# Rescheduling of the MoE row selection, selection-matrix transpose and result add-back across PE and ScalarE

A Trainium2 kernel in raw Bass, reviewed for correctness before it was run.

## The reference

~~~python
import jax, jax.numpy as jnp
from jax import lax
import numpy as np
D_MODEL = 1024
BATCH = 1
SEQ = 256
DEPTH = 2
N_A_LAYERS = DEPTH // 2
N_B_LAYERS = DEPTH - N_A_LAYERS
N_DENSE = (DEPTH + 1) // 2
N_MOE = DEPTH // 2
D_RNN = D_MODEL
RNN_BLOCKS = 8
RNN_BLOCK_W = D_RNN // RNN_BLOCKS
CONV_W = 4
LRU_C = 8.0
HEAD_DIM = 64
N_Q_HEADS = D_MODEL // HEAD_DIM
N_KV_HEADS = 4
GROUP = N_Q_HEADS // N_KV_HEADS
WINDOW = 128
BLOCK = 128
ROPE_THETA = 10000.0
D_FF = 3 * D_MODEL
N_EXPERTS = 8
TOP_K = 2
D_FF_EXPERT = 7 * D_MODEL // 2
EPS = 1e-6
F32 = jnp.float32
kernel_name = "hybrid_rglru_yoco_swa_sink_moe"
def rms_norm(x, g):
    x32 = x.astype(F32)
    y = x32 * lax.rsqrt(jnp.mean(x32 * x32, axis=-1, keepdims=True) + EPS)
    return (y * g.astype(F32)).astype(x.dtype)
def modulate(x, g, shift, scale):
    return rms_norm(x, g) * (1 + scale[:, None, :]) + shift[:, None, :]
def rope_tables(positions, dtype):
    inv = ROPE_THETA ** (-jnp.arange(0, HEAD_DIM, 2, dtype=F32) / HEAD_DIM)
    ang = positions.astype(F32)[..., None] * inv
    return jnp.cos(ang)[:, :, None, :].astype(dtype), jnp.sin(ang)[:, :, None, :].astype(dtype)
def rotary(x, cos, sin):
    x1, x2 = jnp.split(x, 2, axis=-1)
    return jnp.concatenate([x1 * cos - x2 * sin, x2 * cos + x1 * sin], axis=-1)
def rglru_mixer(h, w_in, conv_w, conv_b, gx_w, gx_b, ga_w, ga_b, lam, w_out):
    bsz, seq, _ = h.shape
    xb, yb = jnp.split(h @ w_in, 2, axis=-1)
    xp = jnp.pad(xb, ((0, 0), (CONV_W - 1, 0), (0, 0)))
    xc = conv_b + xp[:, 0:seq] * conv_w[0]
    for k in range(1, CONV_W):
        xc = xc + xp[:, k:k + seq] * conv_w[k]
    xblk = xc.reshape(bsz, seq, RNN_BLOCKS, RNN_BLOCK_W)
    r_gate = jax.nn.sigmoid((jnp.einsum('bsnc,ncd->bsnd', xblk, ga_w).reshape(bsz, seq, D_RNN) + ga_b).astype(F32))
    i_gate = jax.nn.sigmoid((jnp.einsum('bsnc,ncd->bsnd', xblk, gx_w).reshape(bsz, seq, D_RNN) + gx_b).astype(F32))
    log_a = -LRU_C * r_gate * jax.nn.softplus(-lam.astype(F32))
    a = jnp.exp(log_a)
    b = jnp.sqrt(-jnp.expm1(2.0 * log_a)) * (i_gate * xc.astype(F32))
    def combine(left, right):
        a1, b1 = left
        a2, b2 = right
        return a1 * a2, a2 * b1 + b2
    _, hs = lax.associative_scan(combine, (a, b), axis=1)
    return (hs.astype(h.dtype) * jax.nn.gelu(yb)) @ w_out
def band_mask(nblk):
    n = jnp.arange(nblk)[:, None, None]
    i = jnp.arange(BLOCK)[None, :, None]
    j = jnp.arange(2 * BLOCK)[None, None, :]
    s = n * BLOCK - BLOCK + j
    d = n * BLOCK + i - s
    return (d >= 0) & (d < WINDOW) & (s >= 0)
def shared_kv(x, c_act, kv_norm, kv_ada_w, kv_ada_b, w_kv, k_norm, cos, sin):
    bsz, seq, _ = x.shape
    shift, scale = jnp.split(c_act @ kv_ada_w + kv_ada_b, 2, axis=-1)
    h = modulate(x, kv_norm, shift, scale)
    k, v = jnp.split(h @ w_kv, 2, axis=-1)
    k = k.reshape(bsz, seq, N_KV_HEADS, HEAD_DIM)
    v = v.reshape(bsz, seq, N_KV_HEADS, HEAD_DIM)
    k = rotary(rms_norm(k, k_norm), cos, sin)
    nblk = seq // BLOCK
    def to_windows(t):
        tb = t.reshape(bsz, nblk, BLOCK, N_KV_HEADS, HEAD_DIM).transpose(1, 0, 2, 3, 4)
        prev = jnp.concatenate([jnp.zeros_like(tb[:1]), tb[:-1]], axis=0)
        return jnp.concatenate([prev, tb], axis=2)
    return to_windows(k), to_windows(v)
def swa_sink_attention(h, w_q, q_norm, sinks, w_o, k_win, v_win, mask, cos, sin):
    bsz, seq, _ = h.shape
    nblk = seq // BLOCK
    q = (h @ w_q).reshape(bsz, seq, N_Q_HEADS, HEAD_DIM)
    q = rotary(rms_norm(q, q_norm), cos, sin)
    qb = q.reshape(bsz, nblk, BLOCK, N_KV_HEADS, GROUP, HEAD_DIM).transpose(1, 0, 2, 3, 4, 5)
    sink = sinks.astype(F32).reshape(N_KV_HEADS, GROUP)
    scale = HEAD_DIM ** -0.5
    def block_attn(args):
        qi, ki, vi, mi = args
        s = jnp.einsum('bqkgd,bskd->bkgqs', qi, ki).astype(F32) * scale
        s = jnp.where(mi[None, None, None], s, -jnp.inf)
        sink_col = jnp.broadcast_to(sink[None, :, :, None, None], s.shape[:-1] + (1,))
        p = jax.nn.softmax(jnp.concatenate([s, sink_col], axis=-1), axis=-1)[..., :-1]
        return jnp.einsum('bkgqs,bskd->bqkgd', p.astype(vi.dtype), vi)
    o = lax.map(block_attn, (qb, k_win, v_win, mask))
    o = o.transpose(1, 0, 2, 3, 4, 5).reshape(bsz, seq, N_Q_HEADS * HEAD_DIM)
    return o @ w_o
def swiglu(h, w_gu, w_down):
    g, u = jnp.split(h @ w_gu, 2, axis=-1)
    return (jax.nn.silu(g) * u) @ w_down
def moe_swiglu(h, w_router, w_gu, w_down):
    bsz, seq, d = h.shape
    t = h.reshape(-1, d)
    logits = (t @ w_router).astype(F32)
    top_v, top_i = lax.top_k(logits, TOP_K)
    top_w = jax.nn.softmax(top_v, axis=-1)
    gates = jnp.sum(jax.nn.one_hot(top_i, N_EXPERTS, dtype=F32) * top_w[..., None], axis=1)
    out = jnp.zeros_like(t)
    for e in range(N_EXPERTS):
        out = out + gates[:, e:e + 1].astype(t.dtype) * swiglu(t, w_gu[e], w_down[e])
    return out.reshape(bsz, seq, d)
def setup_inputs(seed: int = 0) -> dict:
    key = jax.random.key(seed)
    ks = iter(jax.random.split(key, 40))
    nrm = lambda shape, s: jax.random.normal(next(ks), shape, F32) * s
    gain = lambda shape: 1.0 + 0.05 * jax.random.normal(next(ks), shape, F32)
    D = D_MODEL
    x = nrm((BATCH, SEQ, D), 1.0)
    c = nrm((BATCH, D), 1.0)
    offs = jax.random.randint(next(ks), (BATCH, 1), 0, 1024, dtype=jnp.int32)
    positions = (offs + jnp.arange(SEQ, dtype=jnp.int32)[None, :]).astype(jnp.int32)
    ada_w = nrm((DEPTH, D, 6 * D), 0.1 * D ** -0.5)
    ada_b = nrm((DEPTH, 6 * D), 0.02)
    mix_norm = gain((DEPTH, D))
    ffn_norm = gain((DEPTH, D))
    a_w_in = nrm((N_A_LAYERS, D, 2 * D_RNN), D ** -0.5)
    a_conv_w = nrm((N_A_LAYERS, CONV_W, D_RNN), CONV_W ** -0.5)
    a_conv_b = nrm((N_A_LAYERS, D_RNN), 0.02)
    a_gx_w = nrm((N_A_LAYERS, RNN_BLOCKS, RNN_BLOCK_W, RNN_BLOCK_W), RNN_BLOCK_W ** -0.5)
    a_gx_b = nrm((N_A_LAYERS, D_RNN), 0.02)
    a_ga_w = nrm((N_A_LAYERS, RNN_BLOCKS, RNN_BLOCK_W, RNN_BLOCK_W), RNN_BLOCK_W ** -0.5)
    a_ga_b = nrm((N_A_LAYERS, D_RNN), 0.02)
    u = jax.random.uniform(next(ks), (N_A_LAYERS, D_RNN), F32, 0.9, 0.999)
    sig = u ** (1.0 / LRU_C)
    a_lambda = jnp.log(sig) - jnp.log1p(-sig)
    a_w_out = nrm((N_A_LAYERS, D_RNN, D), D_RNN ** -0.5)
    kv_norm = gain((D,))
    kv_ada_w = nrm((D, 2 * D), 0.1 * D ** -0.5)
    kv_ada_b = nrm((2 * D,), 0.02)
    w_kv = nrm((D, 2 * N_KV_HEADS * HEAD_DIM), D ** -0.5)
    k_norm = gain((HEAD_DIM,))
    b_w_q = nrm((N_B_LAYERS, D, N_Q_HEADS * HEAD_DIM), D ** -0.5)
    b_q_norm = gain((N_B_LAYERS, HEAD_DIM))
    b_sinks = nrm((N_B_LAYERS, N_Q_HEADS), 1.0)
    b_w_o = nrm((N_B_LAYERS, N_Q_HEADS * HEAD_DIM, D), (N_Q_HEADS * HEAD_DIM) ** -0.5)
    f_w_gu = nrm((N_DENSE, D, 2 * D_FF), D ** -0.5)
    f_w_down = nrm((N_DENSE, D_FF, D), D_FF ** -0.5)
    m_router = nrm((N_MOE, D, N_EXPERTS), D ** -0.5)
    m_w_gu = nrm((N_MOE, N_EXPERTS, D, 2 * D_FF_EXPERT), D ** -0.5)
    m_w_down = nrm((N_MOE, N_EXPERTS, D_FF_EXPERT, D), D_FF_EXPERT ** -0.5)
    return {"x": x, "c": c, "positions": positions, "ada_w": ada_w, "ada_b": ada_b,
            "mix_norm": mix_norm, "ffn_norm": ffn_norm, "a_w_in": a_w_in, "a_conv_w": a_conv_w,
            "a_conv_b": a_conv_b, "a_gx_w": a_gx_w, "a_gx_b": a_gx_b, "a_ga_w": a_ga_w,
            "a_ga_b": a_ga_b, "a_lambda": a_lambda, "a_w_out": a_w_out, "kv_norm": kv_norm,
            "kv_ada_w": kv_ada_w, "kv_ada_b": kv_ada_b, "w_kv": w_kv, "k_norm": k_norm,
            "b_w_q": b_w_q, "b_q_norm": b_q_norm, "b_sinks": b_sinks, "b_w_o": b_w_o,
            "f_w_gu": f_w_gu, "f_w_down": f_w_down, "m_router": m_router, "m_w_gu": m_w_gu,
            "m_w_down": m_w_down}
def reference(x, c, positions, ada_w, ada_b, mix_norm, ffn_norm, a_w_in, a_conv_w, a_conv_b,
              a_gx_w, a_gx_b, a_ga_w, a_ga_b, a_lambda, a_w_out, kv_norm, kv_ada_w, kv_ada_b,
              w_kv, k_norm, b_w_q, b_q_norm, b_sinks, b_w_o, f_w_gu, f_w_down, m_router,
              m_w_gu, m_w_down):
    cos, sin = rope_tables(positions, x.dtype)
    c_act = jax.nn.silu(c)
    mask = band_mask(x.shape[1] // BLOCK)
    k_win = None
    v_win = None
    for l in range(DEPTH):
        mod = c_act @ ada_w[l] + ada_b[l]
        sh1, sc1, g1, sh2, sc2, g2 = jnp.split(mod, 6, axis=-1)
        if l < N_A_LAYERS:
            h = modulate(x, mix_norm[l], sh1, sc1)
            y = rglru_mixer(h, a_w_in[l], a_conv_w[l], a_conv_b[l], a_gx_w[l], a_gx_b[l],
                            a_ga_w[l], a_ga_b[l], a_lambda[l], a_w_out[l])
        else:
            if l == N_A_LAYERS:
                k_win, v_win = shared_kv(x, c_act, kv_norm, kv_ada_w, kv_ada_b, w_kv, k_norm, cos, sin)
            bi = l - N_A_LAYERS
            h = modulate(x, mix_norm[l], sh1, sc1)
            y = swa_sink_attention(h, b_w_q[bi], b_q_norm[bi], b_sinks[bi], b_w_o[bi],
                                   k_win, v_win, mask, cos, sin)
        x = x + (1 + g1[:, None, :]) * y
        h = modulate(x, ffn_norm[l], sh2, sc2)
        if l % 2 == 0:
            y = swiglu(h, f_w_gu[l // 2], f_w_down[l // 2])
        else:
            y = moe_swiglu(h, m_router[l // 2], m_w_gu[l // 2], m_w_down[l // 2])
        x = x + (1 + g2[:, None, :]) * y
    return x
_drawn_inputs = setup_inputs
def setup_inputs(seed=0):
    import zlib
    import numpy as np
    out = dict(_drawn_inputs(seed))
    spreads = {}
    factors = {'a_gx_b': 4.029, 'a_ga_b': 19.016, 'b_sinks': 21.918, 'k_norm': 3.33, 'b_q_norm': 8.0}
    for name, (base, spread) in spreads.items():
        noise = np.random.default_rng([zlib.crc32(name.encode()), seed]).standard_normal(out[name].shape)
        drawn = base * np.exp(spread * noise) if base else spread * noise
        out[name] = __import__('jax').numpy.asarray(drawn.astype(out[name].dtype))
    for name, factor in factors.items():
        out[name] = (out[name] * factor).astype(out[name].dtype)
    return out
~~~

## The kernel before

This version passed the check below.

Parts that the change does not touch are left out, as marked.

~~~python
import math
from contextlib import ExitStack
import concourse.bass as bass
from concourse import mybir
F32 = mybir.dt.float32
I32 = mybir.dt.int32
F32R = mybir.dt.float32r
BF16 = mybir.dt.bfloat16
ALU = mybir.AluOpType
ACT = mybir.ActivationFunctionType
AX = mybir.AxisListType
P = 128
D = 1024
SEQ = 256
KC = D // P
NB = SEQ // P
D_FF = 3 * D
FE = 7 * D // 2
E = 8
HD = 64
NH = D // HD
NKV = 4
EPS = 1e-6
LRU_C = 8.0
CAP = 96
NBLK = -(-SEQ // CAP)
RING = 7
WB = 4
SLOT = 4096
UC = 512
PAIRS_DENSE = D_FF // (2 * P)
TB = 32
TBLKS = CAP // TB
SW = FE // 2
SUPERS = FE // SW
ROWS = SW // P
SEG = SW // 4
PER_SET = 8
UNITS = 3 * SUPERS * PER_SET
SLOTS = 18
JOB_SLOTS = 16
FIRST = 0
SORTED = E - 1
SLOT_RANK = (0, 3, 4, 1, 5, 6, 2)
FEW = 3
CAP_FEW = 64
BLOCKS = [TBLKS] + [2 if r < FEW else TBLKS for r in SLOT_RANK]
ROW_TURN = 3
ROW_PICK = 4
ADD_STEP = 3
NEG = -1e30
TWO_PI = (6.28125, 0.0019350051879882812, 3.019916050561733e-07)
class Signal:
    def __init__(self, sem):
        self.sem, self.n = sem, 0
    def up(self, ins):
        ins.then_inc(self.sem, 1)
        self.n += 1
def build(nc, x, c, positions, inv_freq, ada_w, ada_b, mix_norm, ffn_norm, a_w_in, a_conv_w, a_conv_b,
          a_gx_w, a_gx_b, a_ga_w, a_ga_b, a_lambda, a_w_out, kv_norm, kv_ada_w, kv_ada_b, w_kv,
          k_norm, b_w_q, b_q_norm, b_sinks, b_w_o, f_w_gu, f_w_down, m_router, m_w_gu, m_w_down, out):
    ctx = ExitStack()
    with ctx:
        def sb(name, shape, dt=F32):
            return ctx.enter_context(nc.sbuf_tensor(name, shape, dt))
        def sem(name):
            return ctx.enter_context(nc.semaphore(name))
        ring_all = sb("ring", [P, RING * SLOT])
        ring = [ring_all[:, i * SLOT:(i + 1) * SLOT] for i in range(RING)]
        xT = sb("xT", [P, KC, SEQ])
        A = sb("A", [P, KC, SEQ])
        cols = sb("cols", [P, 224])
        mod = sb("mod", [P, 112])
        aff = sb("aff", [P, 40])
        gate1 = sb("gate1", [P, 32])
        cact = sb("cact", [P, 8])
        lru = sb("lru", [P, 8, 8])
# ... lines 78 to 116 left out
        psum = ctx.enter_context(nc.psum_tensor("psum", [P, 8, 512], F32))
        bank = [psum[:, i, :] for i in range(8)]
        with ExitStack() as region:
            def shared(name, shape, dt=F32):
                return region.enter_context(nc.sbuf_tensor(name, shape, dt))
            H = shared("H", [P, KC, SEQ])
            G = shared("G", [P, KC, SEQ])
            B = shared("B", [P, KC, SEQ])
            C = shared("C", [P, KC, SEQ])
# ... lines 126 to 140 left out
        with ExitStack() as region:
# ... lines 142 to 149 left out
            ring_more = shared("ring_more", [P, 2 * SW])
            pick = shared("pick", [P, NB, E, CAP])
        ada_acc = lambda v: (sqb if v % 4 < 2 else qw)[:, v % 2, :]
        cpad = dup[:, 0:32 * KC].rearrange("p (k m) -> p k m", k=KC)
# ... lines 154 to 162 left out
        PT = flat(G)[:, 0:12 * P].rearrange("p (b n) -> p b n", b=4)
        htok = A[:, :, :].rearrange("p k n -> p (k n)").rearrange("p (b n) -> p b n", b=NB)
        xin = Dd[:, :, :].rearrange("p k n -> p (k n)").rearrange("p (b n) -> p b n", b=NB)
        rt_aff = H[:, 0, 0:KC * E].rearrange("p (k e) -> p k e", k=KC)
# ... lines 167 to 173 left out
        selg = rms[:, 0:NB * CAP].rearrange("p (b n) -> p b n", b=NB)
        selT = rstd[0:CAP, :]
        back = silu[:, :, :].rearrange("p b n -> p (b n)")
        square = lambda i: rt[:, 0:7, :, :].rearrange("p a b e -> p (a b e)")[
# ... lines 178 to 181 left out
        CA_BIAS, CA_MIX = 0, 112
        CB = P
        CB_FFN, CB_KVN, CB_CONVW, CB_CONVB, CB_GXB, CB_GAB, CB_LAM, CB_C = (
            CB, CB + 16, CB + 24, CB + 56, CB + 64, CB + 72, CB + 80, CB + 88)
        NB_ROWS = 96
# ... lines 187 to 277 left out
        turn_mm = sem("turn_mm")
        turn_set = sem("turn_set")
        add_mm = sem("add_mm")
        added = sem("added")
        cpad_ready = sem("cpad_ready")
# ... lines 283 to 286 left out
        g2_done = sem("g2_done")
        rows_mm = sem("rows_mm")
        xe_scaled = sem("xe_scaled")
        y_moved = sem("y_moved")
        y_ready = sem("y_ready")
        y_plain = sem("y_plain")
        sel_ready = sem("sel_ready")
# ... lines 294 to 299 left out
        silu_ready = sem("silu_ready")
        hs_ready = sem("hs_ready")
        hT_ready = sem("hT_ready")
        back_mm = sem("back_mm")
# ... lines 304 to 307 left out
        def moe_part(gu, down, kind, t, c):
            if kind == "d":
                rows_of = down[SW * t:SW * t + SW, :].rearrange("(p i) n -> p (i n)", p=P)
                return rows_of[:, SW * c:SW * c + SW]
            c0 = SW * t + (FE if kind == "u" else 0)
            return gu[c * P:(c + 1) * P, c0:c0 + SW]
        def job_raw(slot):
            return ring_all[:, SW * slot:SW * slot + SW]
        def job_pair(gu, down, kind, t, c, i):
            at = SW * (i % JOB_SLOTS)
            dst = ring_all[:, at:at + 2 * SW]
            if kind == "d":
                rows_of = down[SW * t:SW * t + SW, :].rearrange("(p i) n -> p (i n)", p=P)
                return dst, rows_of[:, SW * c:SW * c + 2 * SW]
            c0 = SW * t + (FE if kind == "u" else 0)
            return (dst.rearrange("p (k n) -> p k n", k=2),
# ... lines 324 to 337 left out
        def unit(name, parts, used_by):
            name_of[name] = len(units)
            units.append(parts)
            last_use.append(used_by)
        def task_end(T):
            return acc_full[T % 2], ACC_FULL_AT[T]
        ACC_FULL_AT = {T: T // 2 + 1 for T in range(10)}
        ADA_IN_DENSE = 15
        ADA_ROWS = 4
        TURNED = range(10, 26)
# ... lines 348 to 351 left out
        def moe_order(experts):
            prev = None
            for e in range(experts):
                for t in range(SUPERS):
                    yield "g", e, t
                    yield "u", e, t
# ... lines 358 to 372 left out
        DSTEPS = len(dense_steps)
# ... lines 374 to 392 left out
        ADA_LATE = [v for v in range(10, 10 + ADA_IN_DENSE) if ada_turn_at_step.get(v, DSTEPS) >= DSTEPS]
# ... lines 394 to 456 left out
        ACC_FREE_AT = {T: T // 2 + 1 for T in range(6)}
# ... lines 458 to 499 left out
        CONSTS = 15 + SORTED
# ... lines 501 to 506 left out
        ROWS_ON_SP = 5
        block = ctx.enter_context(nc.Block())
        @block.sync
        def _(sp):
# ... lines 511 to 543 left out
            for p, (n, i) in enumerate(pieces):
                cols_of_i = slice(512 * i, 512 * i + 512)
                sp.wait_ge(added, len(pieces) * (E - 1) + p + 1)
                sp.dma_start(out[0][n * P:(n + 1) * P, cols_of_i], acc[:, n, cols_of_i]).then_inc(out_set, 16)
            sp.wait_ge(out_set, 16 * len(pieces))
            def job(j, e, blk=0):
                gu = m_w_gu[0][bass.ds(e, 1)].rearrange("o r n -> (o r) n")
# ... lines 551 to 567 left out
        def _(pool):
# ... lines 569 to 583 left out
            do(nc.gpsimd.memset(mask[:, :], 0.0))
            for i, (sign, op) in enumerate(((1, ALU.is_ge), (-1, ALU.is_gt), (1, ALU.is_ge))):
                m = mask[:, i * P:(i + 1) * P]
                do(nc.gpsimd.affine_select(out=m, in_=m, compare_op=op, fill=NEG, base=0,
# ... lines 588 to 594 left out
            for e in range(E):
                for n in range(NB):
                    nc.gpsimd.tensor_scalar(pick[:, n, e, :], iota[:, 0:CAP], listed[:, n, e:e + 1], None,
                                            ALU.is_equal).then_inc(pick_ready, 1)
        @block.scalar
        def _(act):
            step = Signal(act_step)
            def then(ins, signal=None):
                s = signal or step
                s.up(ins)
                act.wait_ge(s.sem, s.n)
# ... lines 606 to 701 left out
            def dense_hi(n):
                t, part = dense_steps[n]
                if part == 0 or (part == 4 and t % 2 == 0):
                    slot, at = full_at[name_of[("gu", t) if part == 0 else ("down", t // 2)]]
                    act.wait_ge(ring_full[slot], at)
# ... lines 707 to 714 left out
            for k in range(KC):
                act.wait_ge(fx_ready, k + 1)
                nc.scalar.activation(fh[:, k, :], A[:, k, :], ACT.Copy).then_inc(fh_ready, 1)
            for n, (t, part) in enumerate(dense_steps):
                if n >= WB:
                    dense_hi(n)
# ... lines 721 to 723 left out
                m = t - 1 if part < 4 else t
                if (part == 0 and t) or (m == PAIRS_DENSE - 1 and part == 4):
                    act.wait_ge(dense_used, dense_steps.index((m, 3)) + 1)
                    after(act, gl_ready, m)
                    for i in range(2):
                        nc.scalar.activation(silu[:, i, :], bank[i][:, 0:SEQ], ACT.Silu).then_inc(silu_done, 1)
                if (part == 1 and t) or (m == PAIRS_DENSE - 1 and part == 4):
                    act.wait_ge(hid_done, m + 1)
                    nc.scalar.activation(gh[:, m % 2, :, :], silu[:, :, :], ACT.Copy).then_inc(gh_ready, 1)
# ... lines 733 to 789 left out
            for p in range(NH // 2):
                if p + 1 < NH // 2:
                    exps(p + 1)
                if p == 1:
                    for at, v in enumerate((27, 26)):
                        act.wait_ge(late_mm, at + 1)
                        nc.scalar.activation(late_acc[:, v - 26, :], late_bank(v)[:, :], ACT.Copy).then_inc(late_done, 1)
# ... lines 797 to 813 left out
            for half in range(2):
                for n in range(NB):
                    then(nc.scalar.activation(htok[:, n, 512 * half:512 * half + 512], xrow_bank(n, half)[:, :],
                                              ACT.Identity, scale=row_rstd[:, n:n + 1]), ht)
            for n in range(NB):
# ... lines 819 to 823 left out
            def take(first):
                for i in range(2):
# ... lines 826 to 829 left out
                    ins.then_inc(xe_ready, 1)
            def scale_rows(e):
                act.wait_ge(rows_mm, e)
                for k in range(KC):
                    ins = nc.scalar.activation(xe[:, e % 2, k, 0:TB * BLOCKS[e]], picked(e, k), ACT.Identity,
                                               scale=aff[:, 32 + k:33 + k], bias=mod[:, 88 + k:89 + k])
                ins.then_inc(xe_scaled, 1)
            def copy_turned(e):
                n = TB * BLOCKS[e]
                act.wait_ge(turn_mm, e + 1)
                nc.scalar.activation(selT[0:n, :], bank[5][0:n, 0:SEQ], ACT.Copy).then_inc(turn_set, 1)
            def g2_bias():
                act.dma_start(g2row[:, :], ada_b[1][None, 5 * D:6 * D].to_broadcast([P, D])).then_inc(g2_bias_in, 16)
            def silu_few(q, g_end):
                act.wait_ge(unit_used, g_end)
                after(act, hs_ready, q)
                nc.scalar.activation(sg[:, 0:2, :], gate_banks[:, 0:2, 0:SEG], ACT.Silu).then_inc(silu_ready, 1)
            def silu_of(q, g_end):
                act.wait_ge(unit_used, g_end)
                after(act, hs_ready, q)
                nc.scalar.activation(sg[:, :, :], gate_banks[:, :, 0:SEG], ACT.Silu).then_inc(silu_ready, 1)
            def last_quarter(b, signal):
                return nc.scalar.activation(y[TB * b:TB * b + TB, 768:1024], y_banks[96:128, 256 * b:256 * b + 256],
                                            ACT.Copy).then_inc(signal, 1)
            def y_out(e):
                act.wait_ge(unit_used, used_up_to(moe_sets, "d", e, SUPERS - 1))
                after(act, add_mm, len(pieces) * e)
                if not three[e]:
                    nc.scalar.activation(y[0:CAP_FEW, 512:1024], y_banks[CAP_FEW:P, 0:512], ACT.Copy).then_inc(y_moved, 1)
                    return
                for b in range(TBLKS):
                    last_quarter(b, y_moved)
            take(1)
            g2_bias()
            for s, (kind, e, t) in enumerate(moe_sets):
                if kind != "g":
                    continue
                if t == SUPERS - 1 and e:
                    y_out(e - 1)
                (silu_of if three[e] else silu_few)(SUPERS * e + t, PER_SET * (s + 1))
                if t == SUPERS - 1:
                    copy_turned(e)
                    if e + 1 < E:
                        scale_rows(e + 1)
            y_out(E - 1)
            def job(j, e, blk=0):
                take(j * 2 + (3 - 2 * E))
                for s, (kind, _, t) in enumerate(job_sets):
                    if kind == "g":
                        silu_of(j * SUPERS + t, j * UNITS + PER_SET * (s + 1))
                act.wait_ge(unit_used, j * UNITS + UNITS)
                nc.scalar.activation(y[0:CAP, 0:768], y_banks[0:CAP, 0:768], ACT.Copy).then_inc(y_plain, 1)
                for b in range(TBLKS):
                    last_quarter(b, y_plain)
                act.wait_ge(selT_mm, j + (1 - E))
                nc.scalar.activation(selT, bank[7][0:CAP, 0:SEQ], ACT.Copy).then_inc(selT_ready, 1)
            act.wait_ge(cnt_ready, 1)
            more_jobs(act, job)
        @block.vector
        def _(dve):
            step = Signal(dve_step)
            v_ = nc.vector
            def then(ins, signal=None):
                s = signal or step
                s.up(ins)
                dve.wait_ge(s.sem, s.n)
            dve.wait_ge(par_tp, 1)
            then(v_.tensor_copy(cols[:, 0:P + NB_ROWS], bank[5][:, 0:P + NB_ROWS]), Signal(cols_ready))
            xs = Signal(x_new)
            for i in range(4):
                dve.wait_ge(x_tp, i + 1)
# ... lines 901 to 923 left out
            def ada(v):
# ... lines 925 to 929 left out
                if v == 3:
                    affine(0, 8, CA_MIX, mr)
                elif v == 5:
                    gate(0, 16)
                elif v == 9:
                    affine(8, 32, CB_FFN, mr)
                elif v == 11:
                    gate(1, 40)
                elif v == 15:
                    affine(16, 56, CB_KVN)
                elif v == 19:
                    affine(24, 72, CA_MIX + 8, mr)
                elif v == 21:
                    gate(2, 80)
                elif v == 25:
                    affine(32, 96, CB_FFN + 8, mr)
                    then(v_.tensor_tensor(rt_aff, rt_w[:, :, :], aff[:, 32:40][:, :, None].to_broadcast([P, KC, E]),
# ... lines 947 to 1058 left out
            for i in range(4):
# ... lines 1060 to 1064 left out
                for k in (2 * i, 2 * i + 1):
                    dve.wait_ge(fh_ready, k + 1)
                    v_.tensor_tensor(fl[:, k, :], A[:, k, :], fh[:, k, :].bitcast(F32), ALU.subtract).then_inc(fl_ready, 1)
            for n, (t, part) in enumerate(dense_steps):
                if n >= WB:
                    dense_lo(n)
                if n == DSTEPS // 2:
                    angles()
                m = t - 1 if part < 4 else t
                if (part == 0 and t) or (m == PAIRS_DENSE - 1 and part == 4):
                    for i in range(2):
                        dve.wait_ge(silu_done, 2 * m + i + 1)
                        ins = v_.tensor_tensor(silu[:, i, :], silu[:, i, :], bank[i][:, SEQ:2 * SEQ], ALU.mult)
                    ins.then_inc(hid_done, 1)
                if (part == 1 and t) or (m == PAIRS_DENSE - 1 and part == 4):
                    dve.wait_ge(gh_ready, m + 1)
                    v_.tensor_tensor(gl[:, m % 2, :, :], silu[:, :, :], gh[:, m % 2, :, :].bitcast(F32),
# ... lines 1082 to 1192 left out
            R = lambda i: rt[:, i, :, 0:E]
# ... lines 1194 to 1237 left out
            def product(q, u_end):
                dve.wait_ge(unit_used, u_end)
                dve.wait_ge(silu_ready, q + 1)
                after(dve, hT_ready, q)
                v_.tensor_tensor(hs[:, :, :], sg[:, :, :], up_banks[:, :, 0:SEG], ALU.mult).then_inc(hs_ready, 1)
            def product_few(q, u_end):
                dve.wait_ge(unit_used, u_end)
                dve.wait_ge(silu_ready, q + 1)
                after(dve, hT_ready, q)
                v_.tensor_tensor(hs[:, 0:2, :], sg[:, 0:2, :], up_banks[:, 0:2, 0:SEG], ALU.mult).then_inc(hs_ready, 1)
            def turn_hidden(t, q):
                dve.wait_ge(hs_ready, q + 1)
                for g in range(4):
                    for j in range(TBLKS):
# ... lines 1252 to 1255 left out
            def turn_few(t, q):
                dve.wait_ge(hs_ready, q + 1)
                for g in range(4):
                    for j in range(2):
# ... lines 1260 to 1300 left out
            def y_scale(e):
                dve.wait_ge(unit_used, used_up_to(moe_sets, "d", e, SUPERS - 1))
                after(dve, add_mm, len(pieces) * e)
                n, c = (CAP, 768) if three[e] else (CAP_FEW, 512)
                v_.tensor_tensor(y[0:n, 0:c], y_banks[0:n, 0:c], g2row[0:n, 0:c], ALU.mult).then_inc(y_ready, 1)
                dve.wait_ge(y_moved, y_moves[e + 1])
                v_.tensor_tensor(y[0:n, c:1024], y[0:n, c:1024], g2row[0:n, c:1024], ALU.mult).then_inc(y_ready, 1)
            def add_rows(e):
                if e == 0:
                    dve.wait_ge(xrow_done, 2 * NB)
                for p, (n, i) in enumerate(pieces):
                    dve.wait_ge(add_mm, len(pieces) * e + p + 1)
                    part = acc[:, n, 512 * i:512 * i + 512]
                    v_.scalar_tensor_tensor(out=part, in0=bank[3 + p][:, :], scalar=tg[:, n, e:e + 1], in1=part,
# ... lines 1315 to 1360 left out
        def _(pe):
# ... lines 1362 to 1369 left out
            keep_clock(bank[2][:, :], 5)
            pe.wait_ge(par_in, 16 * len(rows))
            transposed(bank[5][:, 0:P], pa_rows[:, :], ident[:, :])
            transposed(bank[5][:, P:P + NB_ROWS], pb_rows[0:NB_ROWS, :], ident[0:NB_ROWS, 0:NB_ROWS]).then_inc(par_tp, 1)
# ... lines 1374 to 1387 left out
            def acc_bank():
                T = tasks[0]
# ... lines 1390 to 1406 left out
            def ada(v):
# ... lines 1408 to 1413 left out
                for i in range(UC // P):
                    last = mm(ada_bank(v)[:, i:i + 1], ada_acc(v)[:, i * P:(i + 1) * P], ones[:, 0:1],
                              start=True, stop=True)
                last.then_inc(ada_mm, 1)
            def ada_sums(v):
                pe.wait_ge(ada_done, v - 1)
                pe.wait_ge(ada_sum, ada_sum_at(v))
                for j in range(4):
                    last = mm(bank[2 + v % 2][32 * j:32 * j + 32, 0:P], ones[:, 0:32],
                              ada_acc(v)[:, j * P:(j + 1) * P], start=True, stop=True)
                last.then_inc(ada_rows, 1)
            def ada_turn(v):
# ... lines 1426 to 1450 left out
            def mix_in(T):
# ... lines 1452 to 1455 left out
                else:
                    for k in range(KC):
                        pe.wait_ge(h_done, k + 1)
                        for a in range(2):
                            last = in_products(T, k, a, start=k == 0 and a == 0, stop=k == KC - 1, skip_group_check=True)
                last.then_inc(xb_full, 1)
            def side_in(T, halves=range(2)):
# ... lines 1463 to 1468 left out
            def gates(k):
                w = arrived("gates")
                pe.wait_ge(conv_done, k + 1)
                if k >= 2:
                    pe.wait_ge(gate_free, k - 1)
                mm(gate_bank(k)[:, 0:SEQ], w[:, k * P:(k + 1) * P], C[:, k, :], start=True, stop=True)
                mm(gate_bank(k)[:, SEQ:2 * SEQ], w[:, 1024 + k * P:1024 + (k + 1) * P], C[:, k, :], start=True,
                   stop=True).then_inc(gate_full, 1)
            def mix_out(a, k):
                w = columns(("out", a // 4))
                i = a % 4
                return mm(out_half(a), w[:, k, i * P:(i + 1) * P], C[:, k, :], start=k == 0 and a % 2 == 0,
                          stop=k == KC - 1, skip_group_check=True)
            mix_in(0)
            mix_in(1)
# ... lines 1484 to 1518 left out
            def stationary_split(o, w, xs, start, stop):
                hi, lo = dhi[:, w[0], w[1]:w[1] + P], dlo[:, w[0], w[1]:w[1] + P]
                mm(o, hi, xs[0], start=start, stop=False, skip_group_check=True)
                mm(o, hi, xs[1], start=False, stop=False, skip_group_check=True)
                return mm(o, lo, xs[0], start=False, stop=stop, skip_group_check=True)
            for n, (t, part) in enumerate(dense_steps):
                if part == 0 and t:
                    pe.wait_ge(hid_done, t)
# ... lines 1527 to 1581 left out
            def scores(p):
# ... lines 1583 to 1586 left out
                for j in range(2):
                    lo = HD * j
                    mm(score_bank(j)[:, 0:P], B[lo:lo + HD, p, 0:P], kT[lo:lo + HD, g, 0:P], start=True, stop=True)
                for j in range(2):
                    lo = HD * j
                    last = mm(score_bank(j)[:, P:3 * P], B[lo:lo + HD, p, P:2 * P], kT[lo:lo + HD, g, :], start=True,
                              stop=True)
                last.then_inc(sc_mm, 1)
            def probs_T(p):
# ... lines 1596 to 1603 left out
            def values(p):
# ... lines 1605 to 1611 left out
                for j in range(2):
                    o = heads_bank[HD * j:HD * j + HD, :]
                    p_ = PT[:, 2 * (p % 2) + j, :]
                    mm(o[:, 0:P], v0, p_[:, 0:P], start=True, stop=True)
                    mm(o[:, P:2 * P], v0, p_[:, P:2 * P], start=True, stop=False)
                    last = mm(o[:, P:2 * P], v1, p_[:, 2 * P:3 * P], start=False, stop=True)
                last.then_inc(pv_mm, 1)
            def late_rows(v):
# ... lines 1620 to 1624 left out
            def o_products(k, blocks):
                pe.wait_ge(o_evac, k + 1)
                for a in blocks:
                    w = columns(("o", a // 4))
                    last = mm(o_half(a), w[:, k, (a % 4) * P:(a % 4 + 1) * P], A[:, k, :],
                              start=k == 0 and a % 2 == 0, stop=k == KC - 1, skip_group_check=True)
                    if k == KC - 1 and a % 2:
                        last.then_inc(o_full, 1)
# ... lines 1633 to 1693 left out
            for k in range(KC):
                for n in range(NB):
                    last = mm(bank[0][:, n * E:(n + 1) * E], xT[:, k, n * P:(n + 1) * P], rt_aff[:, k, :],
                              start=k == 0 and n == 0, stop=k == KC - 1, skip_group_check=True)
            last.then_inc(rt_mm, 1)
            keep_clock(bank[2][:, :], 8)
            pe.wait_ge(mask_ready, 1)
            mm(pos_bank[:, 0:E], before[:, :], mskb[:, 0:E], start=True, stop=True)
            mm(pos_bank[:, E:2 * E], before[:, :], mskb[:, E:2 * E], start=True, stop=False)
            mm(pos_bank[:, E:2 * E], ones_b[:, :], mskb[:, 0:E], start=False, stop=True)
            mm(pos_bank[:, 2 * E:3 * E], ones_b[:, :], mskb[:, 0:E], start=True, stop=False)
            mm(pos_bank[:, 2 * E:3 * E], ones_b[:, :], mskb[:, E:2 * E], start=False, stop=True).then_inc(pos_mm, 1)
            keep_clock(bank[2][:, :], 3)
            pe.wait_ge(ht_done, 4)
            def gather(g):
                pe.wait_ge(sel_ready, g + 1)
                for k in range(KC):
                    for n in range(NB):
                        last = mm(bank[6 + k // 4][:, (k % 4) * CAP:(k % 4 + 1) * CAP],
                                  htok[:, n, k * P:(k + 1) * P], sel[:, n, :], start=n == 0, stop=n == NB - 1)
                    if k % 4 == 3:
                        last.then_inc(xg_mm, 1)
            def g2_rows():
                pe.wait_ge(late_done, 2)
                for i in range(2):
                    last = mm(bank[6 + i][:, :], ones[:, :], late_acc[:, i, :], start=True, stop=True)
                last.then_inc(g2_mm, 1)
            def turn_pick(e):
                rows_of = TB * BLOCKS[e]
                pe.wait_ge(pick_ready, NB * E)
                for n in range(NB):
                    last = transposed(bank[5][0:rows_of, n * P:(n + 1) * P], pick[:, n, e, 0:rows_of], ident[:, :])
                last.then_inc(turn_mm, 1)
            def add_piece(e, p):
                rows_of, (n, i) = TB * BLOCKS[e], pieces[p]
                pe.wait_ge(y_ready, 2 * e + i + 1)
                mm(bank[3 + p][:, :], selT[0:rows_of, n * P:(n + 1) * P], y[0:rows_of, 512 * i:512 * i + 512],
                   start=True, stop=True).then_inc(add_mm, 1)
            def pick_rows(e, k):
                for n in range(NB):
                    ins = mm(picked(e, k), htok[:, n, k * P:(k + 1) * P], pick[:, n, e, 0:TB * BLOCKS[e]],
                             start=n == 0, stop=n == NB - 1)
                return ins
            def in_step(banks, b, k, w, few=False):
                first, last = k == 0, k == KC - 1
                block = lambda n: xe[:, b, k, TB * n:TB * n + TB]
                for seg in range(2 if few else TBLKS):
                    for g in range(4):
                        if few:
                            n, c0 = g % 2, SEG * (2 * (g // 2) + seg)
                        else:
                            n, c0 = (g, SEG * seg) if g < TBLKS else (seg, SEG * g)
                        ins = mm(banks[TB * g:TB * g + TB, seg, 0:SEG], block(n), w[:, c0:c0 + SEG], start=first,
                                 stop=last, skip_group_check=True)
                return ins
            def y_pieces(few):
                if few:
                    return [(g, 0, 512, g % 2, 512 * (g // 2)) for g in range(4)]
                return [*[(j, 0, 512, j, 0) for j in range(TBLKS)], *[(TBLKS, 256 * r, 256, r, 768) for r in range(2)],
                        *[(j, 512, 256, j, 512) for j in range(TBLKS)], (TBLKS, 512, 256, 2, 768)]
            def down_step(t, i, raw, few=False):
                begins, last = t == 0 and i == 0, t == SUPERS - 1 and i == ROWS - 1
                for g, o0, n, b, c0 in y_pieces(few):
                    q0 = (D * i + c0) // 256
                    whole = n == 256 or q0 // 7 == (q0 + 1) // 7
                    for part in range(1 if whole else 2):
                        size = n if whole else 256
                        at = D * i + c0 + 256 * part
                        ins = mm(y_banks[TB * g:TB * g + TB, o0 + 256 * part:o0 + 256 * part + size],
                                 hT[:, t % 2, i, TB * b:TB * b + TB], raw(at // SW)[:, at % SW:at % SW + size],
                                 start=begins and part == 0 and o0 in (0, 512), stop=last, skip_group_check=True)
                return ins
            gather(0)
            def arrive(n):
                pe.wait_ge(unit_full[n % SLOTS], unit_at(n))
            for s, (kind, e, t) in enumerate(moe_sets):
                q, n0, few = SUPERS * e + t, PER_SET * s, not three[e]
                if kind == "g":
                    after(pe, silu_ready, q)
                    if t == 0 and e == 0:
                        pe.wait_ge(counts_read, 1)
                        pe.wait_ge(xrow_done, 2 * NB)
                    elif t == 0:
                        pe.wait_ge(xe_scaled, e)
                elif kind == "u":
                    after(pe, hs_ready, q)
                    if e and t == 0:
                        pe.wait_ge(turn_set, e)
                    elif e and t == SUPERS - 1:
                        pe.wait_ge(added, len(pieces) * e)
                else:
                    pe.wait_ge(hT_ready, q + 1)
                    if q == 0:
                        pe.wait_ge(g2_done, 2)
                    elif t == 0:
                        pe.wait_ge(y_ready, 2 * e)
                        pe.wait_ge(added, len(pieces) * e)
                if kind == "d":
                    for i in range(ROWS):
                        for c in range(-(-4 * i // 7), (4 * i + 3) // 7 + 1):
                            arrive(n0 + c)
                        last = down_step(t, i, lambda c: moe_raw((n0 + c) % SLOTS), few)
                        if (4 * i + 4) // 7 > 4 * i // 7:
                            last.then_inc(unit_used, 1)
                        if t == 0 and i == ROW_TURN:
                            pe.wait_ge(hs_ready, q + 2)
                            turn_pick(e)
                        if t == 0 and e + 1 < E and ROW_PICK <= i < ROW_PICK + KC:
                            last = pick_rows(e + 1, i - ROW_PICK)
                            if i == ROW_PICK + KC - 1:
                                last.then_inc(rows_mm, 1)
                    continue
                for k in range(KC):
                    arrive(n0 + k)
                    if s == 0 and k % 4 == 0:
                        pe.wait_ge(xe_ready, 1 + k // 4)
                    banks = gate_banks if kind == "g" else up_banks
                    in_step(banks, e % 2, k, moe_raw((n0 + k) % SLOTS), few).then_inc(unit_used, 1)
                    if s == 2 and k == 4:
                        g2_rows()
                    if kind == "g" and t == SUPERS - 1 and e and 0 <= k - ADD_STEP < len(pieces):
                        add_piece(e - 1, k - ADD_STEP)
            def job(j, e, blk=0):
                def arrive(i):
                    if i % 2 == 0:
                        pe.wait_ge(unit_full[i % JOB_SLOTS], j * per_job + job_full(i % JOB_SLOTS, i))
                gather(j + (1 - E))
                for s, (kind, _, t) in enumerate(job_sets):
                    n0 = PER_SET * s
                    if kind == "g":
                        if t == 0:
                            pe.wait_ge(xe_ready, 2 * j + (4 - 2 * E))
                        pe.wait_ge(silu_ready, j * SUPERS + t)
                    elif kind == "u":
                        pe.wait_ge(hs_ready, j * SUPERS + t)
                    else:
                        pe.wait_ge(hT_ready, j * SUPERS + (t + 1))
                    if kind == "d":
                        for i in range(ROWS):
                            for c in range(-(-4 * i // 7), (4 * i + 3) // 7 + 1):
                                arrive(n0 + c)
                            last = down_step(t, i, lambda c: job_raw((n0 + c) % JOB_SLOTS))
                            if (4 * i + 4) // 7 > 4 * i // 7:
                                last.then_inc(unit_used, 1)
                        continue
                    for k in range(KC):
                        arrive(n0 + k)
                        banks = gate_banks if kind == "g" else up_banks
                        in_step(banks, 0, k, job_raw((n0 + k) % JOB_SLOTS)).then_inc(unit_used, 1)
                pe.wait_ge(y_plain, j * 4 + (4 - 4 * E))
                pe.wait_ge(selg_ready, j + (1 - E))
                for b in range(NB):
                    last = transposed(bank[7][0:CAP, b * P:(b + 1) * P], selg[:, b, :], ident[:, :])
                last.then_inc(selT_mm, 1)
                pe.wait_ge(selT_ready, j + (1 - E))
                for n in range(NB):
                    for i in range(2):
                        mm(bank[(2, 3, 6, 7)[2 * n + i]][:, :], selT[:, n * P:(n + 1) * P],
                           y[0:CAP, 512 * i:512 * i + 512], start=True, stop=True).then_inc(back_mm, 1)
            pe.wait_ge(turn_set, E)
            for p in range(len(pieces)):
                add_piece(E - 1, p)
            pe.wait_ge(added, len(pieces) * E)
            more_jobs(pe, job)
NAMES = ["x", "c", "positions", "inv_freq", "ada_w", "ada_b", "mix_norm", "ffn_norm", "a_w_in", "a_conv_w", "a_conv_b",
         "a_gx_w", "a_gx_b", "a_ga_w", "a_ga_b", "a_lambda", "a_w_out", "kv_norm", "kv_ada_w", "kv_ada_b", "w_kv",
         "k_norm", "b_w_q", "b_q_norm", "b_sinks", "b_w_o", "f_w_gu", "f_w_down", "m_router", "m_w_gu", "m_w_down"]
def kernel(**inputs):
    import numpy as np
    import concourse.bacc as bacc
    from concourse.bass_utils import run_bass_kernel_spmd
    inv = (np.float32(10000.0) ** (-np.arange(0, HD, 2, dtype=np.float32) / np.float32(HD))).astype(np.float32)
    nc = bacc.Bacc("TRN2", target_bir_lowering=False, num_devices=1)
    arrays, args = {}, []
    for name in NAMES:
        a = np.ascontiguousarray(inv[None, :] if name == "inv_freq" else inputs[name])
        arrays[f"in_{name}"] = a
        args.append(nc.dram_tensor(f"in_{name}", a.shape, mybir.dt.from_np(a.dtype), kind="ExternalInput").ap())
    args.append(nc.dram_tensor("out_0", (1, SEQ, D), F32, kind="ExternalOutput").ap())
    build(nc, *args)
    r = run_bass_kernel_spmd(nc, [arrays], core_ids=[0])
    return r.results[0]["out_0"]
~~~

## The change

The change groups the small selection matmuls of the expert pipeline so they interrupt the large weight-streaming matmuls less often. For each expert, the transpose of its selection matrix moves from the first down set to the second. It shares one stop with the row gather for the expert two ahead, and expert 0's first down set gathers expert 1 to start the chain. The four add-back products are issued together in the next expert's second gate set. ScalarE copies the turned matrix and scales the gathered rows just before it moves the previous expert's output.

~~~diff
--- before.py
+++ after.py
@@ -44,11 +44,10 @@
 SLOT_RANK = (0, 3, 4, 1, 5, 6, 2)
 FEW = 3
 CAP_FEW = 64
 BLOCKS = [TBLKS] + [2 if r < FEW else TBLKS for r in SLOT_RANK]
-ROW_TURN = 3
 ROW_PICK = 4
-ADD_STEP = 3
+ADD_STEP = 4
 NEG = -1e30
 TWO_PI = (6.28125, 0.0019350051879882812, 3.019916050561733e-07)
 class Signal:
     def __init__(self, sem):
@@ -864,14 +863,16 @@
             for s, (kind, e, t) in enumerate(moe_sets):
                 if kind != "g":
                     continue
                 if t == SUPERS - 1 and e:
+                    copy_turned(e - 1)
+                    if e + 1 < E:
+                        scale_rows(e + 1)
                     y_out(e - 1)
                 (silu_of if three[e] else silu_few)(SUPERS * e + t, PER_SET * (s + 1))
-                if t == SUPERS - 1:
-                    copy_turned(e)
-                    if e + 1 < E:
-                        scale_rows(e + 1)
+                if t == SUPERS - 1 and e == 0:
+                    scale_rows(1)
+            copy_turned(E - 1)
             y_out(E - 1)
             def job(j, e, blk=0):
                 take(j * 2 + (3 - 2 * E))
                 for s, (kind, _, t) in enumerate(job_sets):
@@ -1723,18 +1724,24 @@
                 pe.wait_ge(pick_ready, NB * E)
                 for n in range(NB):
                     last = transposed(bank[5][0:rows_of, n * P:(n + 1) * P], pick[:, n, e, 0:rows_of], ident[:, :])
                 last.then_inc(turn_mm, 1)
-            def add_piece(e, p):
-                rows_of, (n, i) = TB * BLOCKS[e], pieces[p]
-                pe.wait_ge(y_ready, 2 * e + i + 1)
-                mm(bank[3 + p][:, :], selT[0:rows_of, n * P:(n + 1) * P], y[0:rows_of, 512 * i:512 * i + 512],
-                   start=True, stop=True).then_inc(add_mm, 1)
-            def pick_rows(e, k):
-                for n in range(NB):
-                    ins = mm(picked(e, k), htok[:, n, k * P:(k + 1) * P], pick[:, n, e, 0:TB * BLOCKS[e]],
-                             start=n == 0, stop=n == NB - 1)
-                return ins
+            def add_rows_of(e):
+                rows_of = TB * BLOCKS[e]
+                pe.wait_ge(turn_set, e + 1)
+                if e + 2 < E:
+                    pe.wait_ge(xe_scaled, e + 2)
+                for p, (n, i) in enumerate(pieces):
+                    if n == 0:
+                        pe.wait_ge(y_ready, 2 * e + i + 1)
+                    mm(bank[3 + p][:, :], selT[0:rows_of, n * P:(n + 1) * P], y[0:rows_of, 512 * i:512 * i + 512],
+                       start=True, stop=True).then_inc(add_mm, 1)
+            def pick_rows(e):
+                for k in range(KC):
+                    for n in range(NB):
+                        last = mm(picked(e, k), htok[:, n, k * P:(k + 1) * P], pick[:, n, e, 0:TB * BLOCKS[e]],
+                                  start=n == 0, stop=n == NB - 1)
+                last.then_inc(rows_mm, 1)
             def in_step(banks, b, k, w, few=False):
                 first, last = k == 0, k == KC - 1
                 block = lambda n: xe[:, b, k, TB * n:TB * n + TB]
                 for seg in range(2 if few else TBLKS):
@@ -1776,11 +1783,9 @@
                     elif t == 0:
                         pe.wait_ge(xe_scaled, e)
                 elif kind == "u":
                     after(pe, hs_ready, q)
-                    if e and t == 0:
-                        pe.wait_ge(turn_set, e)
-                    elif e and t == SUPERS - 1:
+                    if e and t == SUPERS - 1:
                         pe.wait_ge(added, len(pieces) * e)
                 else:
                     pe.wait_ge(hT_ready, q + 1)
                     if q == 0:
@@ -1794,15 +1799,15 @@
                             arrive(n0 + c)
                         last = down_step(t, i, lambda c: moe_raw((n0 + c) % SLOTS), few)
                         if (4 * i + 4) // 7 > 4 * i // 7:
                             last.then_inc(unit_used, 1)
-                        if t == 0 and i == ROW_TURN:
-                            pe.wait_ge(hs_ready, q + 2)
-                            turn_pick(e)
-                        if t == 0 and e + 1 < E and ROW_PICK <= i < ROW_PICK + KC:
-                            last = pick_rows(e + 1, i - ROW_PICK)
-                            if i == ROW_PICK + KC - 1:
-                                last.then_inc(rows_mm, 1)
+                        if i == ROW_PICK and (t or e == 0):
+                            if q + 1 < SUPERS * E:
+                                pe.wait_ge(hs_ready, q + 2)
+                            if t:
+                                turn_pick(e)
+                            if e + t + 1 < E:
+                                pick_rows(e + t + 1)
                     continue
                 for k in range(KC):
                     arrive(n0 + k)
                     if s == 0 and k % 4 == 0:
@@ -1810,10 +1815,10 @@
                     banks = gate_banks if kind == "g" else up_banks
                     in_step(banks, e % 2, k, moe_raw((n0 + k) % SLOTS), few).then_inc(unit_used, 1)
                     if s == 2 and k == 4:
                         g2_rows()
-                    if kind == "g" and t == SUPERS - 1 and e and 0 <= k - ADD_STEP < len(pieces):
-                        add_piece(e - 1, k - ADD_STEP)
+                    if kind == "g" and t == SUPERS - 1 and e and k == ADD_STEP:
+                        add_rows_of(e - 1)
             def job(j, e, blk=0):
                 def arrive(i):
                     if i % 2 == 0:
                         pe.wait_ge(unit_full[i % JOB_SLOTS], j * per_job + job_full(i % JOB_SLOTS, i))
@@ -1849,11 +1854,9 @@
                 for n in range(NB):
                     for i in range(2):
                         mm(bank[(2, 3, 6, 7)[2 * n + i]][:, :], selT[:, n * P:(n + 1) * P],
                            y[0:CAP, 512 * i:512 * i + 512], start=True, stop=True).then_inc(back_mm, 1)
-            pe.wait_ge(turn_set, E)
-            for p in range(len(pieces)):
-                add_piece(E - 1, p)
+            add_rows_of(E - 1)
             pe.wait_ge(added, len(pieces) * E)
             more_jobs(pe, job)
 NAMES = ["x", "c", "positions", "inv_freq", "ada_w", "ada_b", "mix_norm", "ffn_norm", "a_w_in", "a_conv_w", "a_conv_b",
          "a_gx_w", "a_gx_b", "a_ga_w", "a_ga_b", "a_lambda", "a_w_out", "kv_norm", "kv_ada_w", "kv_ada_b", "w_kv",
~~~

## The check

The check is the build for the chip, then a run in the instruction-level simulator with its race detector on. The run must end, and the outputs must be finite and agree with the reference within bounds. The ways it can end:

A. it passes
B. a data race: two accesses to the same memory (SBUF, PSUM or DRAM) that nothing orders, a PSUM bank conflict among them
C. a semaphore race: a wait that different increments can meet, or an increment or clear that is not ordered with a wait and can change what the wait sees
D. deadlock or hang: instructions wait on each other for ever, whether the build finds the cycle, the simulator stops, or the run times out
E. NaN or inf turns up in an output or on the way
F. wrong values: finite, but they differ from the reference by more than the check allows
G. a read of memory that was never written or still holds another tile's data, or an access out of bounds
H. the build refuses the kernel: no space, an operand or instruction that the hardware rules do not allow, or a check of the builder such as low-precision accumulation
I. the chip stops the program with an error

## The review, before the run

The sets run g00, u00, g01, u01, d00, g10, u10, d01, g11, u11, d10 and so on. The old `hs_ready, q + 2` wait inside `d(e,0)` only works if `u(e,1)` comes first, which confirms this order.

**New schedule.** `d00` issues `pick_rows(1)`. Each `d(e,1)` issues `turn_pick(e)` and then, if `e + 2 < E`, `pick_rows(e+2)`.

**Counts.**
- `rows_mm` reaches e at `pick_rows(e)`, and `scale_rows(e)` waits for e.
- `xe_scaled` reaches e after `scale_rows(e)`. `add_rows_of(e)` waits for e+2, guarded by `e + 2 < E`.
- `turn_mm` and `turn_set` each reach 8. The last `copy_turned(E - 1)` feeds the last `add_rows_of(E - 1)`.

**Deadlock.** The stop in `d(e-1,1)` waits for product 2e. That product needs `u(e,0)` and silu 2e, both earlier in their streams. The old add pieces wrote the up banks behind `y_ready` alone, so VectorE must already run product 2e before `y_scale(e-1)`. ScalarE's `copy_turned(e-1)`, `scale_rows(e+1)` and `y_out(e-1)` all depend on `d(e-1,1)`, which precedes `g(e,1)`. No cycle was found.

**PSUM.**
- The turn goes to bank 5. The picks appear to go to banks 3 and 4; the definition of `picked` is not shown.
- Both are written after `hs_ready`, so the up banks are drained.
- `add_rows_of` overwrites banks 3 to 6 after `turn_set`, `xe_scaled` and `y_ready`.
- `u(e,1)` waits for `added`. The picks from `d00` are covered by g10's `xe_scaled` wait before u10 writes.
- Dropping the `turn_set` wait at `u(e,0)` is sound, because that turn now comes later.

**SBUF buffers written by ScalarE.**
- `xe[(e+1)%2]` was last read by `u(e-1,1)`, which precedes the pick that raises `rows_mm`.
- `selT` is rewritten only after `turn_mm`, which follows the previous add products on PE.
- `y` is protected by `after(act, add_mm, ...)`.
- Waiting on `y_ready` only for `n == 0` covers both halves in either ordering of `pieces`.

**`pick`: the least trusted place.** GpSimd writes it with 16 `tensor_scalar` instructions, each with `.then_inc(pick_ready, 1)`. These are the last instructions of its block. The only visible wait is `pe.wait_ge(pick_ready, NB * E)`, inside `turn_pick`.

In the old code, `d00` ran `turn_pick(0)` at row 3 and `pick_rows(1, ...)` from row 4. That wait therefore stood before every read of `pick`.

In the new code, `d00` has t = 0, so `if t: turn_pick(e)` is skipped. Since `e + t + 1` is 1, it goes straight to `pick_rows(1)`. That reads `pick[:, n, 1, 0:TB * BLOCKS[e]]` with no `pick_ready` wait. The first such wait on PE now comes in `d01`, after g10 and u10.

Other semaphores do not appear to close the gap:
- `hs_ready >= 2` comes from VectorE.
- `hT_ready` and `g2_done` concern the hidden rows and the g2 row.
- `sel_ready` covers the separate `sel` used by `gather(0)`.
- `counts_read` and `xrow_done` guard other data.
- GpSimd issues nothing after the pick loop whose completion could stand in.

The Trainium skill's architecture page says engines run independently and order themselves only through semaphores. The GpSimd write and the PE read of expert 1's slice are therefore unordered.

In time, `pick` is probably complete long before `d00`, after 32 weight units. NaN or wrong values are thus less likely than a report from the race detector. A hidden VectorE or ScalarE wait on `pick_ready` could order the pair, but the shown code gives no reason for one.

**Numerics.** The products and operands are the same; only their order of issue changes.

Chances: A 13%, B 80%, C 1%, D 2%, E 1%, F 1%, G 1%, H 1%, I 0%.

Forecast: B.

## The result

The version failed with a data race.

~~~text
RaceCondition: Single-core race (core 0)
READ(pick) without proper synchronization with prior op WRITE(pick) which is Pool instruction #30, but this READ is only synchronized with Pool instructions through #27.
Prior Instruction I-2798 :  PL TensorScalarPtr out=[dt.float32@pick_set+96:[[1536, 128], [1, 96]]] in=[dt.float32@iota_set:[[288, 128], [1, 96]], dt.float32@rank_set+33:[[48, 128], [1, 1]]] op0=AluOpType.is_equal reverse0=False op1=AluOpType.bypass reverse1=False apply_transpose=False is_tensor_scalar_addr=False is_scalar_tensor_tensor=False is_tensor_tensor_scan=False negate_second_output=False  update:S[pick_ready]++1
Current Instruction I-9665 :  PE Matmult wait:S[hs_ready]>=2 out=[dt.float32@psum_set+1536:[[4096, 128], [1, 64]]] in=[dt.float32@pick_set+96:[[1536, 128], [1, 64]], dt.float32@A_set:[[2048, 128], [1, 128]]] start_tensor_calc=True stop_tensor_calc=False tile_size=(128, 128) tile_position=(0, 0) 
~~~

## The repair

A later version passed the same check. Against the failing version:

~~~diff
--- before.py
+++ after.py
@@ -1730,18 +1730,19 @@
                 pe.wait_ge(turn_set, e + 1)
                 if e + 2 < E:
                     pe.wait_ge(xe_scaled, e + 2)
                 for p, (n, i) in enumerate(pieces):
                     if n == 0:
                         pe.wait_ge(y_ready, 2 * e + i + 1)
                     mm(bank[3 + p][:, :], selT[0:rows_of, n * P:(n + 1) * P], y[0:rows_of, 512 * i:512 * i + 512],
                        start=True, stop=True).then_inc(add_mm, 1)
             def pick_rows(e):
+                pe.wait_ge(pick_ready, NB * (e + 1))
                 for k in range(KC):
                     for n in range(NB):
                         last = mm(picked(e, k), htok[:, n, k * P:(k + 1) * P], pick[:, n, e, 0:TB * BLOCKS[e]],
                                   start=n == 0, stop=n == NB - 1)
                 last.then_inc(rows_mm, 1)
             def in_step(banks, b, k, w, few=False):
                 first, last = k == 0, k == KC - 1
                 block = lambda n: xe[:, b, k, TB * n:TB * n + TB]
                 for seg in range(2 if few else TBLKS):
~~~

## Why

**The fault.** `pick` is written by GpSimd in a loop over `e`, then `n`, each write ending in `.then_inc(pick_ready, 1)`. PE reads it in two places: `turn_pick`, which opens with `pe.wait_ge(pick_ready, NB * E)`, and `pick_rows`, which had no such wait of its own.

Before the change, `pick_rows` did not need one. In expert 0's first down set, `turn_pick(e)` ran at row 3 (`ROW_TURN = 3`) and the first `pick_rows(e + 1, 0)` at row 4 (`ROW_PICK = 4`). PE had passed the wait for 16 before any product read `pick`.

The change put the turn behind `if t: turn_pick(e)` and let the stop run for `t or e == 0`. In expert 0's first down set, t is 0 and e is 0, so the turn is skipped and `pick_rows(e + t + 1)` is `pick_rows(1)`. The only wait at that stop is `pe.wait_ge(hs_ready, q + 2)`. VectorE raises that semaphore from its products, so it says nothing of the pick writes. PE's first `pick_ready` wait now stands in the next down set.

**The message.** One row of `pick` is `NB * E * CAP` = 2 · 8 · 96 = 1536 elements, the row step printed for `pick_set`. Offset 96 is n = 0, e = 1.
- The read spans 64 columns, which is `TB * BLOCKS[1]` = 32 · 2.
- It goes to PSUM offset 1536, which is bank 3.
- It carries `wait:S[hs_ready]>=2`, which is `q + 2` for q = 0.

So the reader is the first product of `pick_rows(1)`, and the writer is the loop's third write, after expert 0's two. The report says that the read is synchronized with Pool only through #27, while the write is #30. If the two expert 0 writes are #28 and #29, as the printed loop suggests, then no write of the loop was ordered before this read.

**The repair.** One line does the work: `pe.wait_ge(pick_ready, NB * (e + 1))` at the head of `pick_rows`. For e = 1 the threshold is 4. Each write adds one, in the order e = 0 (n = 0, 1) then e = 1 (n = 0, 1), so the fourth increment belongs to the second half of expert 1's slice. The wait therefore covers every write to the bytes read. It is a true ordering between writer and reader, so it cures the fault and does not only silence the detector.

For experts 2 to 7 the new wait adds nothing. Those calls come in down sets with t = 1, after `turn_pick` has waited for 16. The other lines printed in the repair are context. `add_rows_of`, its `turn_set` and `xe_scaled` waits, the `n == 0` test on `y_ready`, the move of `copy_turned` and the new `ADD_STEP` stay as the change left them. They have no part in the fault, since the later version passed with them.

**Not settled.** The detector reported one pair. The same call's other reads of `pick` stood behind the same waits, but no report on them is shown. Nothing shows whether the values read in the failing run were right, nor what ties PE to Pool as far as #27.

## On a chip

The missing order is real on a chip: the Trainium skill's architecture page says that engines run in parallel and meet only through semaphores, and the code has none between these two accesses. If GpSimd were late, expert 1's rows would be gathered with stale contents of `pick`. The read comes after 32 weight units, so GpSimd has probably finished by then, but no chip run or timing is shown.

## The review in hindsight

The forecast was right, and so was the place. The deciding step was to run the new condition with e = 0 and t = 0: `if t: turn_pick(e)` is skipped, while `e + t + 1` sends PE straight into `pick_rows(1)`. The review compared this with the old rows 3 and 4 and saw that the wait inside `turn_pick` had been guarding a second reader.

It then went through the other semaphores that might stand in, among them `hs_ready`, `hT_ready`, `g2_done` and `sel_ready`. The message agrees: it finds the read synchronized with Pool only through #27, while the write is #30. It also left room for a wait in lines not printed, which was fair with so much of the kernel left out.

The rest of its survey, such as the reuse of `xe`, `selT` and the banks, is consistent with the later version, which passed with those parts unchanged. No real flaw shows.

## What to carry to other kernels

When a change moves or makes conditional a step that contains a semaphore wait, list every later access, on that engine or ordered through it, that relied on the wait, and find what orders each one now. Try the first trip of the new schedule by hand, because a prologue case can skip the step that later trips still pass. A wait placed beside the read moves with the read; count its threshold from the writer's loop order, and check that the increments it counts come from that writer, in that order.
